# A change to a kernel

A Trainium2 kernel in raw Bass. Each change is traced through the code before it is run; then its result is given, and at the end why.

## The inputs

From the reference program:

~~~python
D_MODEL = 1024
BATCH = 1
SEQ = 1024
DEPTH = 1
POOL_WINDOWS = (2, 4, 8, 16)
N_POOL_GROUPS = len(POOL_WINDOWS)
POOL_WIDTH = D_MODEL
POOL_GROUP = POOL_WIDTH // N_POOL_GROUPS
HEAD_DIM = 64
N_Q_HEADS = D_MODEL // HEAD_DIM
N_KV_HEADS = 2
GQA_GROUP = N_Q_HEADS // N_KV_HEADS
WINDOW = 128
BLOCK = 128
ROPE_DIM = HEAD_DIM // 4
ROPE_THETA = 500000.0
Q_WIDTH = N_Q_HEADS * HEAD_DIM
KV_WIDTH = N_KV_HEADS * HEAD_DIM
D_FF = 2816
CONV_WIDTH = 3
EPS = 1e-6
IN_WIDTH = POOL_WIDTH + Q_WIDTH + 2 * KV_WIDTH + 2 * D_MODEL
DEPTH_2 = 2
CTX_LEN = 256
GRID_W = 64
Q_BLOCK = 128
ROPE_THETA_2 = 10000.0
NORM_EPS = 1e-6
N_MIXERS = 2
GQA_HEADS = 16
GQA_KV_HEADS = 4
GQA_GROUP_2 = GQA_HEADS // GQA_KV_HEADS
GQA_HEAD_DIM = 64
GQA_WIDTH = GQA_HEADS * GQA_HEAD_DIM
GQA_KV_WIDTH = GQA_KV_HEADS * GQA_HEAD_DIM
GQA_IN_COLS = 2 * GQA_KV_WIDTH + 2 * GQA_WIDTH
GQA_CTX_COLS = 2 * GQA_KV_WIDTH
MLA_HEADS = 16
MLA_NOPE = 64
MLA_ROPE = 32
MLA_V = 64
MLA_Q_LORA = 384
def setup_inputs(seed=0):
    out = dict(first_inputs(seed))
    for name, value in second_inputs(seed + 1).items():
        if name != "x":
            out[name + "_2"] = value
    return out
def setup_inputs(seed=0):
    import zlib
    import numpy as np
    out = dict(_drawn_inputs(seed))
    spreads = {}
    factors = {'b_gate': 2.956,
     'q_norm': 8.0,
     'k_norm': 8.0,
     'sinks': 8.0,
     'conv_b': 4.179,
     'ctx_2': 8.0,
     'c_ctx_2': 4.734,
     'l0_b_mod_2': 8.0,
     'l0_norm_2': 8.0,
     'l0_q_norm_2': 8.0,
     'l0_k_norm_2': 8.0,
     'l1_b_mod_2': 8.0,
     'l1_norm_2': 8.0,
     'l1_kv_a_norm_2': 8.0,
     'l1_q_a_norm_2': 8.0,
     'l1_w_q_b_2': 5.495,
     'l1_q_norm_2': 8.0,
     'l1_k_nope_norm_2': 8.0,
     'l1_k_rope_norm_2': 8.0}
    for name, (base, spread) in spreads.items():
        noise = np.random.default_rng([zlib.crc32(name.encode()), seed]).standard_normal(out[name].shape)
        drawn = base * np.exp(spread * noise) if base else spread * noise
        out[name] = __import__('jax').numpy.asarray(drawn.astype(out[name].dtype))
    for name, factor in factors.items():
        out[name] = (out[name] * factor).astype(out[name].dtype)
    return out
~~~

## The kernel

This version passes the check below. Parts that the changes do not touch are left out, as marked.

~~~python
from contextlib import ExitStack
import numpy as np
import concourse.bass as bass
from concourse import mybir
F32 = mybir.dt.float32
R32 = mybir.dt.float32r
I32 = mybir.dt.int32
ALU = mybir.AluOpType
ACT = mybir.ActivationFunctionType
AX = mybir.AxisListType
P = 128
D = 1024
KT = D // P
S = 1024
CTX = 256
N = S + CTX
C = 512
DFF = 2816
FT = DFF // P
# ... lines 20 to 34 left out
VEC_AT = {}
# ... lines 36 to 57 left out
class Stream:
    def __init__(self, spec, p0, u0):
        self.name, self.array, self.first, self.panels, self.cols, upp = spec
        self.units_of = {"kv": [2, 8], "l0_v": [7, 3], "l1_a": [2, 2, 2, 3, 3, 3], "l1_knv": [0] * 4, "l1_qg": [4, 2] * 8}.get(self.name) or [upp] * self.panels
        self.upp = upp
        self.p0, self.u0 = p0, u0
        self.units = sum(self.units_of)
# ... lines 65 to 75 left out
EVAC_CREDIT = 4
def mixed_program(nc, A, out):
    ctx = ExitStack()
    with ctx:
        def sem(name):
            return ctx.enter_context(nc.semaphore(name))
        def dram(name, shape):
            return nc.dram_tensor(name, shape, F32, kind="Internal").ap()
        class Scope:
            def __init__(self):
                self.stack = ExitStack()
            def sb(self, name, shape, dt=F32, side="left"):
                return self.stack.enter_context(nc.sbuf_tensor(name, shape, dt, side=side))
            def close(self):
                self.stack.close()
# ... lines 91 to 100 left out
        blocks = base.sb("blocks", [P, P], R32)
        zero = base.sb("zero", [P, 1])
        PBX = ctx.enter_context(nc.psum_tensor("PBX", [P, 3 * C], F32))
        PB = [PBX[:, b * C:b * C + C] for b in range(3)]
        PMX = ctx.enter_context(nc.psum_tensor("PMX", [P, 3 * C], F32))
        PD = [ctx.enter_context(nc.psum_tensor(f"PD{b}", [P, C], F32)) for b in range(2)]
        BANK = [PB[0][:, :], PB[1][:, :], PB[2][:, :], PMX[:, 0:C], PMX[:, C:2 * C], PMX[:, 2 * C:3 * C]]
        SIDE = [PD[0][:, :], PD[1][:, :]]
        def vec(name, k=0, rows=P):
            at = VEC_AT[name] + k
            return VEC[0:rows, at:at + 1]
# ... lines 112 to 134 left out
        def pairs(eng, count, body, peel=False):
            if peel:
                body(0, False)
            if count > 1 + peel:
                with eng.Fori(int(peel), count - 1) as i:
                    body(i, False)
            body(count - 1, True)
# ... lines 142 to 159 left out
        def split_hi(act, st, s, pair, used, idx, cols=None):
# ... lines 161 to 165 left out
        def split_lo(dve, st, s, idx, cols=None):
# ... lines 167 to 170 left out
        def next_hi(act, st, i, last, s):
            if not last:
                split_hi(act, st, s, i + (st.p0 // 2 + 1), i * (2 * st.upp) + (st.u0 + (s + 1) * st.upp),
                         i * 2 + 2 + s)
            else:
                split_hi(act, st.next, s, st.next.p0 // 2, st.u0 + sum(st.units_of[:st.panels - 1 + s]), s)
# ... lines 177 to 181 left out
        def split_stream(pool, st, norm=None, last_by_act=False):
            if norm is not None:
                norm.begin(pool)
            def body(i, last):
                for s in range(2):
                    if last and s and norm is not None:
                        for x in range(norm.nch - 1):
                            norm.add(pool, i, s, x)
                    if not last:
                        split_panel(pool, st, s, i + (st.p0 // 2 + 1), i * (2 * st.upp) + (st.u0 + (s + 1) * st.upp),
                                    i * 2 + 2 + s)
                    elif st.next is not None and not (s and (norm is not None or last_by_act)):
                        done = st.u0 + sum(st.units_of[:st.panels - 1 + s])
                        split_panel(pool, st.next, s, st.next.p0 // 2, done, s)
                    if norm is not None:
                        for x in range(norm.nch - 1 if last and s else 0, norm.nch):
                            norm.add(pool, i, s, x)
            pairs(pool, st.panels // 2, body)
        def ring_sp(sp, st, beside=None):
            def body(i, last):
                if beside is not None:
                    beside(i)
                load_next(sp, st, i, last)
# ... lines 205 to 218 left out
        def project(pe, st, chunks, HH, HL, banks, kt=KT, ready=None, beside=None, first=None, sums=None, tail=None):
# ... lines 220 to 262 left out
            def body(i, last):
                if first is not None and isinstance(i, int) and i == 0:
                    {"together": together, "last_k_after": last_k_after}[first]()
                    return
                for s in range(2):
                    pe.wait_ge(w_split, i * 2 + (SPLIT_CREDIT + st.p0 + s + 1))
                    for c, (o, n) in enumerate(chunks):
                        u = s * len(chunks) + c
                        unit_begin(pe, i * st.upp * 2 + (st.u0 + u), banks)
                        for k in range(kt):
                            if ready is not None and s == 0:
                                ready(c, k)
                            mm = product(s, c, k, u % banks)
                            if tail is not None and last and (u, k) == tail:
                                sums(0)
                        mm.then_inc(units_done, 1)
                if beside is not None:
                    beside(i)
            pairs(pe, st.panels // 2, body, peel=first is not None)
        def add_residual(dve, st, chunks, banks, gate=None, beside=None, to=None, norm=None):
            U = 2 * len(chunks)
# ... lines 284 to 286 left out
            def body(i, last):
                for u in range(U):
# ... lines 289 to 292 left out
                    ps = BANK[u % banks][:, 0:n]
# ... lines 294 to 363 left out
        norm_sems = [sem(f"norm_{x}") for x in ("squares", "sum", "rsqrt", "scaled", "hi", "lo")]
        norms_before = [0, 0]
        class Norm:
            def __init__(self, name, scope, chunks, gain, shift, HH, HL, src, first=0, kt=KT, dim=D, ring=4):
                self.RING = ring
                self.src, self.first, self.kt, self.dim = src, first, kt, dim
                self.chunks, self.gain, self.shift, self.HH, self.HL = chunks, gain, shift, HH, HL
                self.SQ = [scope.sb(f"{name}_sq{b}", [P, C]) for b in range(self.RING)]
                self.T = [scope.sb(f"{name}_t{b}", [P, C]) for b in range(2)]
                self.RS = [scope.sb(f"{name}_rs{b}", [P, C]) for b in range(2)]
                self.sq, self.acc, self.rs, self.t, self.hi, self.lo = norm_sems
                self.j0, self.c0 = norms_before
                norms_before[0] += len(chunks) * kt
                norms_before[1] += len(chunks)
# ... lines 378 to 443 left out
        ahead_sems = [sem(f"ahead_{x}") for x in ("squares", "added", "sums", "rsqrt", "scaled", "hi", "lo")]
        ahead_before = [0, 0, 1]
        class NormAhead:
            def __init__(self, st, chunks, gain, shift, T):
                self.st, self.chunks, self.gain, self.shift = st, chunks, gain, shift
                self.order = [2, 0, 1] if len(chunks) > st.upp else list(range(len(chunks)))
                self.nch = len(chunks)
                self.T = T
                self.sq, self.acc, self.sum, self.rs, self.t, self.hi, self.lo = ahead_sems
                self.j0, self.c0, self.a0 = ahead_before
                ahead_before[0] += KT * len(chunks)
                ahead_before[1] += len(chunks)
                ahead_before[2] += KT * len(chunks) + 1
            def into(self, HH, HL):
                self.HH, self.HL = HH, HL
            def act_squares(self, act):
                U, upp = 2 * self.nch, self.st.upp
# ... lines 461 to 468 left out
                def body(i, last):
                    for u in range(U):
                        if last and u == U - 1:
                            act.preload_act_table_set(LN_EXP)
                            self.act_rsqrt(act, 0)
                            next_hi(act, self.st, i, True, 1)
                        square(i, u)
                pairs(act, KT // 2, body)
            def begin(self, eng):
                if self.a0 == 1:
                    eng.sem_inc(self.acc, 1)
                eng.wait_ge(units_done, self.st.u0)
                eng.memset(ACC[:, :], 0.0).then_inc(self.acc, 1)
            def add(self, pool, i, s, x):
                U = 2 * self.nch
                u, c = s * self.nch + x, self.order[x]
                o, n = self.chunks[c]
                pool.wait_ge(self.sq, i * U + (self.j0 + u + 1))
                pool.wait_ge(self.acc, i * U + (self.a0 + u + 1))
                pool.tensor_tensor(ACC[:, o:o + n], ACC[:, o:o + n], SQ[u % 2][:, 0:n], ALU.add).then_inc(self.acc, 1)
            def pe_sum(self, pe, c):
                o, n = self.chunks[c]
                if c == 2:
                    pe.wait_ge(self.rs, 2 * self.c0 + 2)
                pe.wait_ge(self.acc, self.a0 + 1 + (KT - 1) * self.nch + self.order.index(c) + 1)
                pe.matmul(SIDE[c % 2][:, 0:n], ones[:, :].bitcast(F32), ACC[:, o:o + n], start=True, stop=True).then_inc(self.sum, 1)
            def act_rsqrt(self, act, c):
# ... lines 496 to 498 left out
                act.activation(r, SIDE[c % 2][:, 0:n], ACT.Ln, bias=EPS, scale=1.0 / D).then_inc(self.rs, 1)
                act.wait_ge(self.rs, 2 * (self.c0 + c) + 1)
                act.activation(r, r, ACT.Exp, scale=-0.5).then_inc(self.rs, 1)
# ... lines 502 to 511 left out
            def ready(self, pe):
                return lambda c, k: pe.wait_ge(self.lo, self.j0 + c * KT + k + 1)
            def dve(self, dve):
                for c, (o, n) in enumerate(self.chunks):
                    dve.wait_ge(self.rs, 2 * (self.c0 + c) + 2)
                    def low(k):
                        j = self.j0 + c * KT + k
                        dve.wait_ge(self.hi, j + 1)
                        dve.scalar_tensor_tensor(out=self.HL[:, k, o:o + n], in0=self.T[k % 2][:, 0:n],
                                                 scalar=self.shift(k, c), in1=self.HH[:, k, o:o + n].bitcast(F32),
                                                 op0=ALU.add, op1=ALU.subtract).then_inc(self.lo, 1)
                    for k in range(KT):
# ... lines 524 to 526 left out
                        dve.scalar_tensor_tensor(out=self.T[k % 2][:, 0:n], in0=X[:, k, o:o + n], scalar=self.gain(k, c),
                                                 in1=ACC[:, o:o + n], op0=ALU.mult, op1=ALU.mult).then_inc(self.t, 1)
# ... lines 529 to 534 left out
        HH = h1.sb("h1_hi", [P, KT, S], R32, "right")
        HL = h1.sb("h1_lo", [P, KT, S], R32, "right")
        rope1 = Scope()
        COS1 = rope1.sb("cos1", [P, S])
        SIN1 = rope1.sb("sin1", [P, S])
# ... lines 540 to 563 left out
        def pool_pe(pe):
            project(pe, STREAM["u"], CHUNKS_X, HH, HL, 4, ready=norm1.ready(pe), first="together")
            st = STREAM["pool"]
            for g in range(4):
                s = g % 2
                pe.wait_ge(w_split, SPLIT_CREDIT + st.p0 + g + 1)
# ... lines 570 to 579 left out
        def pool_act(act):
            st, sp_ = STREAM["u"], STREAM["pool"]
            def mixed(u):
                act.wait_ge(units_done, sp_.u0 + u + 1)
                tile = u // 2
                act.activation(MIX[:, tile, (u % 2) * C:(u % 2) * C + C], BANK[u % 4], ACT.Copy,
                               scale=vec("pool_scale", tile)).then_inc(unit_evac, 1)
            for j in range(8):
                if j:
                    act.wait_ge(pool_res, j)
                for c in range(2):
                    u = 2 * j + c
                    act.wait_ge(units_done, st.u0 + u + 1)
                    act.activation(UP[:, PAD + c * C:PAD + c * C + C], BANK[u % 4], ACT.Copy).then_inc(unit_evac, 1)
# ... lines 594 to 603 left out
        def pool_dve(dve):
# ... lines 605 to 609 left out
            for j in range(8):
                g = j // 2
                dve.wait_ge(unit_evac, EVAC_CREDIT + STREAM["u"].u0 + 2 * j + 2)
                src, dst, other, lo = UP, SA, SB, 0
                for d in range(g + 1):
                    step = 1 << d
                    lo += step
                    dve.tensor_tensor(dst[:, lo:], src[:, lo:], src[:, lo - step:PAD + S - step], ALU.add)\
                       .then_inc(pool_win, 1)
                    w_count += 1
                    dve.wait_ge(pool_win, w_count)
                    src, dst, other = dst, other, dst
                dve.tensor_tensor(src[:, PAD:2 * PAD], src[:, PAD:2 * PAD], CORR[:, g * PAD:(g + 1) * PAD], ALU.mult)\
                   .then_inc(pool_win, 1)
                w_count += 1
                dve.wait_ge(pool_win, w_count)
                res = SB if src is SA else SA
                dve.scalar_tensor_tensor(out=res[:, PAD:], in0=src[:, PAD:], scalar=1.0 / WINDOWS[g], in1=UP[:, PAD:],
                                         op0=ALU.mult, op1=ALU.subtract).then_inc(pool_res, 1)
                dve.wait_ge(pool_hi, j + 1)
                dve.tensor_tensor(POOLL[:, j, :], res[:, PAD:], POOLH[:, j, :].bitcast(F32), ALU.subtract)\
                   .then_inc(pool_lo, 1)
                dve.wait_ge(pool_lo, j + 1)
        class HeadBuffers:
# ... lines 634 to 652 stand in the diff
                act.wait_ge(self.split, j + (self.j0 + 1))
                r = self.rows
                act.activation(self.b.SQ[b][0:r, 0:n], ps, ACT.Square).then_inc(self.sq, 1)
                act.activation(self.b.ZG[b][0:r, 0:n], ps, ACT.Copy, scale=self.gain).then_inc(self.evacuated, 1)
            def scaled(self, j):
                return self.l0 + 2 * j + 1
            def act_square(self, act, j, b, ps, n):
                if j < 2:
                    act.wait_ge(self.split, j + (self.j0 + 1))
                act.activation(self.b.SQ[b][0:self.rows, 0:n], ps, ACT.Square).then_inc(self.sq, 1)
            def dve_scale_split(self, dve, ps, j, b, n, pair):
                r, B = self.rows, self.b
                t1 = B.T1[0:r, 0:n]
                dve.wait_ge(self.split, j + (self.j0 + 2))
                dve.wait_ge(self.rs, j * 2 + (2 * self.j0 + 2))
                dve.scalar_tensor_tensor(out=t1, in0=ps, scalar=self.gain, in1=B.RS[b][0:r, 0:n], op0=ALU.mult, op1=ALU.mult)\
                   .then_inc(self.link, 1)
                dve.wait_ge(self.link, self.scaled(j))
                dve.wait_ge(self.stored[b], pair * 32 + (16 * self.j0 + 32))
                dve.tensor_copy(B.QH[b][0:r, 0:n], t1).then_inc(self.link, 1)
                dve.wait_ge(self.link, self.scaled(j) + 1)
                dve.tensor_tensor(B.QL[b][0:r, 0:n], t1, B.QH[b][0:r, 0:n].bitcast(F32), ALU.subtract)\
                   .then_inc(self.split, 1)
            def act_scale(self, act, j, b, n):
                act.wait_ge(self.mean, j + (self.j0 + 1))
                r = self.b.RS[b][0:self.rows, 0:n]
                act.activation(r, SIDE[b][0:self.rows, 0:n], ACT.Ln, bias=EPS, scale=1.0 / self.dim).then_inc(self.rs, 1)
                act.wait_ge(self.rs, j * 2 + (2 * self.j0 + 1))
                act.activation(r, r, ACT.Exp, scale=-0.5).then_inc(self.rs, 1)
            def dve_finish(self, dve, evac, j, b, o, n, pair):
                r, B = self.rows, self.b
                zg, zs, t1 = B.ZG[b][0:r, 0:n], B.ZS[0:r, 0:n], B.T1[0:r, 0:n]
                step = [0]
                def link(ins):
                    step[0] += 1
                    ins.then_inc(self.link, 1)
                    dve.wait_ge(self.link, j * self.links + (self.l0 + step[0]))
                dve.wait_ge(self.evacuated, evac)
                dve.wait_ge(self.split, j + (self.j0 + 2))
                if self.tables:
                    cos, sin = self.tables
                    dve.tensor_tensor(t1, zg, cos[0:r, o:o + n], ALU.mult).then_inc(self.link, 1)
                    step[0] += 1
                    link(dve.stream_shuffle(zs, zg, self.mask))
                    link(dve.tensor_tensor(zs, zs, sin[0:r, o:o + n], ALU.mult))
                    link(dve.tensor_tensor(t1, t1, zs, ALU.add))
                dve.wait_ge(self.rs, j * 2 + (2 * self.j0 + 2))
                link(dve.tensor_tensor(t1, t1 if self.tables else zg, B.RS[b][0:r, 0:n], ALU.mult))
                dve.wait_ge(self.stored[b], pair * 32 + (16 * self.j0 + 32))
                link(dve.tensor_copy(B.QH[b][0:r, 0:n], t1))
# ... lines 703 to 711 stand in the diff
                    return
                dve.sem_inc(self.split, 2)
                for b in range(2):
                    dve.sem_inc(self.stored[b], 32)
            def sp_store(self, sp, j, b, dst_hi, dst_lo, rows, n):
                sp.wait_ge(self.split, j + (self.j0 + 3))
                sp.dma_start(dst_hi, self.b.QH[b][rows, 0:n].bitcast(F32)).then_inc(self.stored[b], 16)
                sp.dma_start(dst_lo, self.b.QL[b][rows, 0:n].bitcast(F32)).then_inc(self.stored[b], 16)
        def body_units(st, chunks, per_panel=1):
            return [(s, m, c, o, n) for s in range(2) for m in range(per_panel) for c, (o, n) in enumerate(chunks)]
        def lagged(eng, st, U, begin, finish, finish_first=False, after=None):
            begin(0, 0)
            def body(i, last):
                for u in range(1, U + 1):
                    if finish_first:
                        finish(i, u - 1)
                    if u < U or not last:
                        begin(i + u // U, u % U)
                    if after is not None and u < U and (u + 1) % (U // 2) == 0:
                        after(i, last, 2 * u // U)
# ... lines 732 to 757 stand in the diff
            U = len(units)
            def products(i, u):
                s, m, c, o, n = units[u]
                if m == 0 and c == 0:
                    pe.wait_ge(w_split, i * 2 + (SPLIT_CREDIT + st.p0 + s + 1))
                unit_begin(pe, i * U + (st.u0 + u), banks)
                ps = BANK[u % banks][0:width, 0:n]
                for k in range(kt):
                    if ready is not None and s == 0 and m == 0:
                        ready(c, k)
                    at = m * kt * width + k * width
# ... lines 769 to 775 stand in the diff
            def body(i, last):
                load_next(sp, st, i, last)
                for u, (s, m, c, o, n) in enumerate(units):
                    rows, hi, lo = stores(i, s, m, o, n)
                    hd.sp_store(sp, i * U + u, u % 2, hi, lo, rows, n)
            pairs(sp, st.panels // 2, body)
            total = st.panels * len(chunks) * per_panel
            for b in range(2):
                sp.wait_ge(hd.stored[b], 32 + 16 * (hd.j0 + total))
        class Values:
            def __init__(self, name, scope, width):
                self.width = width
                self.VH = [scope.sb(f"{name}_hi{b}", [P, width], R32) for b in range(2)]
                self.VL = [scope.sb(f"{name}_lo{b}", [P, width], R32) for b in range(2)]
                self.hi, self.stored = sem(f"{name}_hi"), [sem(f"{name}_stored{b}") for b in range(2)]
            def units(self, tiles, panels):
                return [(s, t) for s in range(panels) for t in range(tiles)]
            def pe(self, pe, st, first, panels, tiles, u_first, HH, HL, kt, banks):
                for j, (s, t) in enumerate(self.units(tiles, panels)):
                    slot = (first + s) % 2
                    if t == 0:
                        pe.wait_ge(w_split, SPLIT_CREDIT + st.p0 + first + s + 1)
                    unit_begin(pe, st.u0 + u_first + j, banks)
                    ps = BANK[(u_first + j) % banks][:, 0:self.width]
                    for k in range(kt):
                        w = slice(k * self.width, (k + 1) * self.width)
                        tok = slice(t * P, (t + 1) * P)
                        mm = split3(pe, ps, HH[:, k, tok], HL[:, k, tok], w_hi[slot][:, w], w_lo[slot][:, w],
                                    k == 0, k == kt - 1)
                    mm.then_inc(units_done, 1)
            def act(self, act, st, panels, tiles, u_first, banks):
                for j, _ in enumerate(self.units(tiles, panels)):
                    act.wait_ge(units_done, st.u0 + u_first + j + 1)
                    if j >= 2:
                        act.wait_ge(self.stored[j % 2], 32 * (j // 2))
                    act.activation(self.VH[j % 2][:, :], BANK[(u_first + j) % banks][:, 0:self.width], ACT.Copy).then_inc(self.hi, 1)
            def dve(self, dve, st, panels, tiles, u_first, banks):
                for j, _ in enumerate(self.units(tiles, panels)):
                    dve.wait_ge(self.hi, j + 1)
                    dve.tensor_tensor(self.VL[j % 2][:, :], BANK[(u_first + j) % banks][:, 0:self.width],
                                      self.VH[j % 2][:, :].bitcast(F32), ALU.subtract).then_inc(unit_evac, 1)
            def sp(self, sp, st, panels, tiles, u_first):
                for j, (s, t) in enumerate(self.units(tiles, panels)):
                    sp.wait_ge(unit_evac, EVAC_CREDIT + st.u0 + u_first + j + 1)
                    for d, v in ((vh_d, self.VH), (vl_d, self.VL)):
                        sp.dma_start(d[t, :, s * self.width:(s + 1) * self.width], v[j % 2][:, :].bitcast(F32))\
                          .then_inc(self.stored[j % 2], 16)
                n = tiles * panels
                for b in range(2):
                    sp.wait_ge(self.stored[b], 32 * ((n + 1 - b) // 2))
# ... lines 826 to 832 stand in the diff
        rope1.close()
        def rope1_sp(sp):
            sp.dma_start(POS_I[:, :], A["positions"][0, :].partition_broadcast(P)).then_inc(pos_loaded, 16)
        def rope1_dve(dve):
            count = [0]
            def link(ins):
                count[0] += 1
                ins.then_inc(rope_link, 1)
                dve.wait_ge(rope_link, count[0])
            magic = 1.5 * 2.0 ** 23
            two_pi = 2.0 * np.pi
            c1 = 6.28125
            c2 = float(np.float32(np.round((two_pi - c1) * 2.0 ** 20) / 2.0 ** 20))
            c3 = float(np.float32(two_pi - c1 - c2))
            dve.wait_ge(pos_loaded, 16)
            link(dve.tensor_copy(ANG[:, :], POS_I[:, :]))
            link(dve.tensor_scalar(ANG[:, :], ANG[:, :], vec("inv_freq"), None, ALU.mult))
            link(dve.tensor_scalar(TURN[:, :], ANG[:, :], 1.0 / two_pi, magic, ALU.mult, ALU.add))
            link(dve.tensor_scalar(TURN[:, :], TURN[:, :], magic, None, ALU.subtract))
            for c in (c1, c2, c3):
                link(dve.scalar_tensor_tensor(out=ANG[:, :], in0=TURN[:, :], scalar=-c, in1=ANG[:, :],
                                              op0=ALU.mult, op1=ALU.add))
            pi = float(np.nextafter(np.float32(np.pi), np.float32(0)))
            link(dve.tensor_scalar(COS1[:, :], ANG[:, :], two_pi / 4, None, ALU.add))
            link(dve.tensor_scalar(TURN[:, :], COS1[:, :], pi, -two_pi, ALU.is_gt, ALU.mult))
            link(dve.tensor_tensor(COS1[:, :], COS1[:, :], TURN[:, :], ALU.add))
            link(dve.tensor_scalar(COS1[:, :], COS1[:, :], pi, -pi, ALU.min, ALU.max))
            link(dve.tensor_scalar(ANG[:, :], ANG[:, :], pi, -pi, ALU.min, ALU.max))
        def rope1_sign(dve):
            dve.wait_ge(rope_sin, 2)
            dve.tensor_scalar(SIN1[:, :], SIN1[:, :], vec("sin_sign"), None, ALU.mult).then_inc(rope_link, 1)
            dve.wait_ge(rope_link, 13)
        def rope1_act(act):
            act.wait_ge(rope_link, 12)
            act.activation(COS1[:, :], COS1[:, :], ACT.Sin).then_inc(rope_sin, 1)
            act.activation(SIN1[:, :], ANG[:, :], ACT.Sin).then_inc(rope_sin, 1)
# ... lines 869 to 874 left out
        def kv1_sp(sp):
# ... lines 876 to 880 left out
            for b in range(2):
                sp.wait_ge(heads_k1.stored[b], 32 + 16 * (heads_k1.j0 + 2))
        def kv1_pe(pe):
            st = STREAM["kv"]
            pe.wait_ge(w_split, SPLIT_CREDIT + st.p0 + 1)
# ... lines 886 to 910 left out
        B = P
# ... lines 912 to 943 left out
        SQ = [x_scope.sb(f"norm_sq{b}", [P, C], side="right") for b in range(2)]
# ... lines 945 to 1117 left out
        def swa_act(act):
# ... lines 1119 to 1132 left out
            def row(K):
# ... lines 1134 to 1143 left out
                for h in range(2):
                    at = VEC_AT["sinks"] + 2 * p + h
# ... lines 1146 to 1212 left out
        def swa_dve(dve):
# ... lines 1214 to 1216 left out
            at = VEC_AT["sinks"]
# ... lines 1218 to 1222 left out
            def evac(m):
                p, attn, c = gate_kind(m)
                at = VEC_AT["b_gate"] + 8 * attn + p
                dve.wait_ge(units_done, GATES.u0 + m + 1)
                if m >= 2:
                    before, was_attn, _ = gate_kind(m - 2)
# ... lines 1229 to 1234 left out
            def gated(m):
                p, _, c = gate_kind(m)
# ... lines 1237 to 1258 left out
            def final(f):
# ... lines 1260 to 1267 left out
                T = swa_T[:, :, :].rearrange("p t s -> p (t s)")
# ... lines 1269 to 1320 left out
        class MixSplit:
            def __init__(self, name, scope, src, n):
                self.src, self.n = src, n
                self.H = scope.sb(f"{name}_hi", [P, KT, n], R32)
                self.L = scope.sb(f"{name}_lo", [P, KT, n], R32)
                self.hi, self.lo = sem(f"{name}_hi_done"), sem(f"{name}_lo_done")
# ... lines 1327 to 1334 left out
            def pe(self, pe, st, chunks, banks, sums=None, tail=None):
                project(pe, st, chunks, self.H, self.L, banks, ready=lambda c, k: pe.wait_ge(self.lo, k + 1),
                        sums=sums, tail=tail)
# ... lines 1338 to 1411 left out
        def ffn_dve(dve):
# ... lines 1413 to 1416 left out
            for g, (f0, nf) in enumerate(FFN_GROUPS):
                st = STREAM[f"up{g}"]
                with dve.Fori(0, nf) as i:
                    for s in range(2):
                        dve.wait_ge(unit_evac, i * 4 + (EVAC_CREDIT + st.u0 + 2 * s + 2))
                        dve.wait_ge(hidden, i * 3 + (3 * f0 + CR_HID))
                        at, col = VEC_AT["conv_w"], s * FT + f0
# ... lines 1424 to 1446 left out
        class SiluGates:
            def __init__(self, name, scope, st, chunks, banks):
                self.st, self.chunks, self.banks = st, chunks, banks
                self.U = 2 * len(chunks)
                self.before = st.first // 2 * 16
                self.G = [scope.sb(f"{name}{u}", [P, C]) for u in range(self.U)]
                self.stored = gate_stored
            def pe(self, pe, HH, HL, norm=None):
# ... lines 1455 to 1457 left out
                else:
                    project(pe, self.st, self.chunks, HH, HL, self.banks, ready=norm.ready(pe), first="together",
                            sums=lambda c: norm.pe_sum(pe, c))
# ... lines 1461 to 1471 left out
                def body(i, last):
                    load_next(sp, self.st, i, last)
                    for u in range(self.U):
                        s, c = divmod(u, len(self.chunks))
                        o, n = self.chunks[c]
                        sp.wait_ge(unit_evac, i * self.U + (EVAC_CREDIT + self.st.u0 + u + 1))
                        sp.dma_start(gate_d[bass.ds(i * 2 + (self.st.first + s), 1), :, o:o + n].rearrange("o p n -> (o p) n"),
                                     self.G[u][:, 0:n]).then_inc(self.stored[u], 16)
# ... lines 1480 to 1488 left out
        class Attention:
            LAG = 3
            def __init__(self, name, scope, chunks, keys, scale, layout, mix, first):
# ... lines 1492 to 1553 left out
                def body(i, last):
                    for k in range(lag, self.SB + lag):
                        if k < self.SB or not last:
                            step(i + k // self.SB, k % self.SB, last)
                        finish(i, k)
# ... lines 1559 to 1626 left out
            def pe(self, pe):
# ... lines 1628 to 1657 left out
                def scores(i, k):
                    q, c, t, first, _ = self.steps[k]
# ... lines 1660 to 1699 left out
            def act(self, act):
# ... lines 1701 to 1704 left out
                def row(i, q, c, g):
# ... lines 1706 to 1709 left out
                    act.activation(dst, self.BC[r:r + 1, 0:n], ACT.Copy).then_inc(self.row_done, 1)
                def probs(i, k, between):
# ... lines 1712 to 1719 left out
                    act.activation(self.PH[k % 4][:, 0:n], self.PF[k % 4][:, 0:n], ACT.Copy).then_inc(self.hi, 1)
                def rden(i, k):
# ... lines 1722 to 1728 left out
                    act.activation(self.RD[:, 0:n], self.RD[:, 0:n], ACT.Exp, scale=-1.0).then_inc(self.rden, 1)
# ... lines 1730 to 1738 left out
                def body(i, last):
                    for k in range(lag, SB + lag):
                        def reciprocal():
                            self.ended(rden, i, k, lags)
                        if k < SB or not last:
                            step(i + k // SB, k % SB, last, reciprocal)
                        else:
                            reciprocal()
                pairs(act, HEADS // 2, body)
            def low(self, eng, i, k):
                n = self.chunks[self.steps[k][1]][1]
                eng.wait_ge(self.hi, i * self.SB + (k + 1))
                eng.tensor_tensor(self.PL[k % 4][:, 0:n], self.PF[k % 4][:, 0:n], self.PH[k % 4][:, 0:n].bitcast(F32),
                                  ALU.subtract).then_inc(self.lo_dve if self.dve_lo(k) else self.lo_pool, 1)
            def pool(self, pool):
                pool.sem_inc(self.lo_pool, self.n_pool)
                def body(i, last):
                    for k in range(self.SB):
                        if not self.dve_lo(k):
                            self.low(pool, i, k)
                pairs(pool, HEADS // 2, body)
            def dve(self, dve):
# ... lines 1761 to 1777 left out
                def final(i, k):
# ... lines 1779 to 1789 left out
                    dve.tensor_tensor(m, self.T[h, 0:n], self.G[h, o:o + n], ALU.mult).then_inc(self.fin, 1)
# ... lines 1791 to 1799 left out
                            if t + len(self.tiles_of(c, t)) == self.chunks[c][1] // P:
                                diag(i, c, g, tile)
                    if k and self.dve_lo(k - 1):
                        self.low(dve, i, k - 1)
                self.run(dve, step, lambda i, k: self.ended(final, i, k, self.lags), max(self.lags))
        early0 = Scope()
        gqa_first = head_buffers("gqa", early0, 0, "gqa", N)
        lay0 = Scope()
        LH = lay0.sb("l0_hi", [P, KT, N], R32)
        LL = lay0.sb("l0_lo", [P, KT, N], R32)
        l0norm.into(LH, LL)
        TAB0 = [lay0.sb(f"l0_table{t}", [P, N]) for t in range(2)]
        tmp = Scope()
        gates0 = SiluGates("l0_gate1", tmp, STREAM["l0_g1"], CHUNKS_ALL, 6)
        tmp.close()
        tables_loaded = sem("tables_loaded")
# ... lines 1816 to 1823 stand in the diff
        gates1 = SiluGates("l0_gate2", tmp, STREAM["l0_g2"], CHUNKS_ALL, 6)
        tmp.close()
        lay0.close()
        def tables0_sp(sp):
            for t in range(2):
                sp.dma_start(TAB0[t][:, :], A["tables"][t, :, :]).then_inc(tables_loaded, 16)
        def l0q_sp(sp):
            heads_sp(sp, heads_q0, STREAM["l0_q"], CHUNKS_ALL,
                     lambda i, s, m, o, n: (slice(0, P), rows_of(qh_d, i * 256 + s * P, P, o, n),
                                            rows_of(ql_d, i * 256 + s * P, P, o, n)))
        def l0q_pe(pe):
            heads_pe(pe, heads_q0, STREAM["l0_q"], CHUNKS_ALL, 3, LH, LL)
        def l0q_act(act):
            heads_act(act, heads_q0, STREAM["l0_q"], CHUNKS_ALL, 3)
        def l0q_dve(dve):
            dve.wait_ge(tables_loaded, 32)
            heads_dve(dve, heads_q0, STREAM["l0_q"], CHUNKS_ALL)
        def l0k_sp(sp):
            heads_sp(sp, heads_k0, STREAM["l0_k"], CHUNKS_ALL,
                     lambda i, s, m, o, n: (slice(0, P), rows_of(kh_d, s * P, P, o, n), rows_of(kl_d, s * P, P, o, n)))
        def l0k_pe(pe):
            heads_pe(pe, heads_k0, STREAM["l0_k"], CHUNKS_ALL, 3, LH, LL)
        def l0k_act(act):
            heads_act(act, heads_k0, STREAM["l0_k"], CHUNKS_ALL, 3)
        def l0k_dve(dve):
            heads_dve(dve, heads_k0, STREAM["l0_k"], CHUNKS_ALL)
# ... lines 1850 to 1853 left out
        def l0v_pe(pe):
            st = STREAM["l0_v"]
            pe.wait_ge(unit_evac, EVAC_CREDIT + st.u0)
            for group in (range(0, 3), range(3, 6), range(6, NT)):
                for half in range(2):
                    if group[0] == 0:
                        pe.wait_ge(w_split, SPLIT_CREDIT + st.p0 + half + 1)
# ... lines 1861 to 1889 left out
            def body(i, last):
                mods_sp(sp, i * 2 + 16, mod_w0)
                load_next(sp, st, i, last)
                mods_sp(sp, i * 2 + 17, mod_w0)
# ... lines 1894 to 1948 left out
        hb1 = HeadBuffers("heads_l1", tmp)
# ... lines 1950 to 2047 left out
        def l1a_act(act):
            st = STREAM["l1_a"]
            def evac(u):
# ... lines 2051 to 2078 left out
        def knv_pe(pe):
# ... lines 2080 to 2096 left out
            def key(j):
# ... lines 2098 to 2106 left out
                for k in range(2):
                    at = m * 2 * P + k * P
# ... lines 2109 to 2127 left out
        def knv_act(act):
# ... lines 2129 to 2138 left out
            def scale(j):
# ... lines 2140 to 2233 left out
        def qg_sp(sp):
# ... lines 2235 to 2238 left out
            def body(i, last):
# ... lines 2240 to 2251 left out
                for u in range(4):
                    m, c = divmod(u, 2)
                    o, n = CHUNKS_X[c]
                    at = i * 192 + m * 96
# ... lines 2256 to 2265 left out
        def qg_pe(pe):
# ... lines 2267 to 2270 left out
            def body(i, last):
                def head(u):
# ... lines 2273 to 2277 left out
                    for k in range(3):
                        at = m * 288 + k * 96
# ... lines 2280 to 2295 left out
                def mean(u):
# ... lines 2297 to 2327 left out
            def body(i, last):
                act.preload_act_table_set(LN_EXP)
                for u in range(4):
                    act.wait_ge(units_done, i * 6 + (st.u0 + ((1, 2, 3, 4) if last else (1, 2, 3, 5))[u]))
                    heads_ql.act_raw(act, i * 4 + u, u % 2, BANK[u][0:96, :], C)
                    if u == 3 and not last:
                        split_hi(act, st, 0, i + (st.p0 // 2 + 1), i * 6 + (st.u0 + 5), i * 2 + 2, 576)
                    heads_ql.act_scale(act, i * 4 + u, u % 2, C)
                for c in range(2):
                    act.wait_ge(units_done, i * 6 + (st.u0 + ((5, 6) if last else (4, 6))[c]))
                    act.wait_ge(g1_stored[c], i * 16 + 16)
                    act.activation(G1[c][:, :], BANK[4 + c], ACT.Silu).then_inc(unit_evac, 1)
                if not last:
                    split_hi(act, st, 1, i + (st.p0 // 2 + 1), i * 6 + (st.u0 + 6), i * 2 + 3)
# ... lines 2342 to 2345 left out
            def body(i, last):
                for u in range(4):
                    o, n = CHUNKS_X[u % 2]
                    heads_ql.dve_finish(dve, i * 6 + (EVAC_CREDIT + st.u0 + u + 1), i * 4 + u, u % 2, o, n, i * 2 + u // 2)
                    if u >= 2 and not last:
                        split_lo(dve, st, u - 2, i * 2 + u, (576, 1024)[u - 2])
# ... lines 2352 to 2370 left out
            def body(i, last):
                load_next(sp, st, i, last)
                for u in range(4):
                    s, c = divmod(u, 2)
                    sp.wait_ge(unit_evac, i * 4 + (EVAC_CREDIT + st.u0 + u + 1))
                    sp.dma_start(out[bass.ds(i * 2 + s, 1), :, c * C:(c + 1) * C].rearrange("o p n -> (o p) n"),
                                 X2[:, bass.ds(i * 2 + s, 1), c * C:(c + 1) * C].rearrange("p o n -> p (o n)"))\
                      .then_inc(out_stored, 16)
# ... lines 2379 to 2382 left out
        def _(sp):
# ... lines 2384 to 2427 left out
        def _(act):
# ... lines 2429 to 2470 left out
        def _(dve):
# ... lines 2472 to 2521 left out
        def _(pe):
# ... lines 2523 to 2561 left out
        def _(pool):
# ... lines 2563 to 2589 left out
def _axial(rot):
# ... lines 2591 to 2595 left out
    cos = np.concatenate([np.cos(r), np.cos(r), np.cos(c), np.cos(c)])
# ... lines 2597 to 2627 left out
def _layout(a):
# ... lines 2629 to 2631 left out
    two = lambda v: np.concatenate([v, v])[:, None]
# ... lines 2633 to 2651 left out
    l0, l1 = a["l0_w_in_2"], a["l1_w_in_2"]
# ... lines 2653 to 2695 left out
~~~

## The check

Each version is built for the chip and then run in the instruction-level simulator with its race detector on. The run must end, and the outputs must be finite and agree with the reference within bounds. A version can fail by a data race, a semaphore race, a deadlock, NaN or inf, wrong values, a read of memory that it has not written, or a refusal by the build. The simulator fills memory that was never written with NaN and refuses most reads of bytes that still belong to an earlier tile.

## Change 1, to the kernel above

~~~diff
--- before.py
+++ after.py
@@ -634,19 +634,26 @@
             def __init__(self, name, scope):
                 def two(what, dt=F32):
                     return [scope.sb(f"{name}_{what}{b}", [P, C], dt) for b in range(2)]
-                self.ZG, self.SQ, self.RS = two("zg"), two("sq"), two("rs")
+                self.ZG = two("zg")
+                inner = Scope()
+                self.SQ, self.RS = [[inner.sb(f"{name}_{what}{b}", [P, C]) for b in range(2)] for what in ("sq", "rs")]
+                inner.close()
+                self.SQR, self.RSR = two("sq_low", R32), two("sq_high", R32)
                 self.QH, self.QL = two("qh", R32), two("ql", R32)
                 self.ZS, self.T1 = scope.sb(f"{name}_zs", [P, C]), scope.sb(f"{name}_t1", [P, C])
         head_sems = [sem(f"heads_{x}") for x in ("squares", "mean", "rsqrt", "link", "split", "stored0", "stored1")]
-        heads_before = [0, 0]
+        squares_split = sem("heads_squares_split")
+        heads_before = [0, 0, 0, 0]
         class Heads:
-            def __init__(self, units, bufs, rows, dim, gain, sums, tables, mask, evacuated=None):
+            def __init__(self, units, bufs, rows, dim, gain, sums, tables, mask, evacuated=None, split_squares=False):
                 self.evacuated = unit_evac if evacuated is None else evacuated
                 self.b, self.rows, self.dim, self.gain, self.sums = bufs, rows, dim, gain, sums
                 self.tables, self.mask = tables, mask
                 self.links = 6 if tables else 2
                 (self.sq, self.mean, self.rs, self.link, self.split, *self.stored) = head_sems
-                self.j0, self.l0 = heads_before
+                self.j0, self.l0, self.s0, self.p0 = heads_before
+                heads_before[2] += units * (2 if split_squares else 1)
+                heads_before[3] += units if split_squares else 0
                 heads_before[0] += units
                 heads_before[1] += units * self.links
             def act_raw(self, act, j, b, ps, n):
@@ -703,9 +710,52 @@
                 dve.tensor_tensor(B.QL[b][0:r, 0:n], t1, B.QH[b][0:r, 0:n].bitcast(F32), ALU.subtract)\
                    .then_inc(self.split, 1)
             def pe_mean(self, pe, j, b, n):
-                pe.wait_ge(self.sq, j + (self.j0 + 1))
+                pe.wait_ge(self.sq, j + (self.s0 + 1))
                 r = self.rows
                 pe.matmul(SIDE[b][0:r, 0:n], self.sums.bitcast(F32), self.b.SQ[b][0:r, 0:n], start=True, stop=True)\
+                  .then_inc(self.mean, 1)
+            def act_begin(self, act, j, b, ps, n):
+                act.wait_ge(self.split, j + (self.j0 + 1))
+                act.activation(self.b.SQ[b][:, 0:n], ps, ACT.Square).then_inc(self.sq, 1)
+            def act_halves(self, act, j, b, ps, n):
+                act.activation(self.b.ZG[b][:, 0:n], ps, ACT.Copy, scale=self.gain).then_inc(self.evacuated, 1)
+                act.wait_ge(self.sq, j * 2 + (self.s0 + 1))
+                act.activation(self.b.RSR[b][:, 0:n], self.b.SQ[b][:, 0:n], ACT.Copy).then_inc(self.sq, 1)
+            def act_high(self, act, j, b, n, pair):
+                act.wait_ge(self.link, j * self.links + (self.l0 + 5))
+                act.wait_ge(self.stored[b], pair * 32 + (16 * self.j0 + 32))
+                act.activation(self.b.QH[b][:, 0:n], self.b.T1[:, 0:n], ACT.Copy).then_inc(self.link, 1)
+            def dve_squares_low(self, dve, j, b, n):
+                dve.wait_ge(self.sq, j * 2 + (self.s0 + 2))
+                sq = self.b.SQ[b][:, 0:n]
+                dve.tensor_tensor(self.b.SQR[b][:, 0:n], sq, self.b.RS[b][:, 0:n], ALU.subtract).then_inc(squares_split, 1)
+            def dve_cos(self, dve, evac, j, b, o, n):
+                dve.wait_ge(self.evacuated, evac)
+                dve.wait_ge(self.link, j * self.links + self.l0)
+                dve.tensor_tensor(self.b.T1[:, 0:n], self.b.ZG[b][:, 0:n], self.tables[0][:, o:o + n], ALU.mult)\
+                   .then_inc(self.link, 1)
+            def dve_rotate(self, dve, j, b, o, n):
+                zs, t1 = self.b.ZS[:, 0:n], self.b.T1[:, 0:n]
+                at = self.l0 + 1
+                dve.stream_shuffle(zs, self.b.ZG[b][:, 0:n], self.mask).then_inc(self.link, 1)
+                dve.wait_ge(self.link, j * self.links + (at + 1))
+                dve.tensor_tensor(zs, zs, self.tables[1][:, o:o + n], ALU.mult).then_inc(self.link, 1)
+                dve.wait_ge(self.link, j * self.links + (at + 2))
+                dve.tensor_tensor(t1, t1, zs, ALU.add).then_inc(self.link, 1)
+                dve.wait_ge(self.link, j * self.links + (at + 3))
+            def dve_scaled(self, dve, j, b, n):
+                t1 = self.b.T1[:, 0:n]
+                dve.wait_ge(self.rs, j * 2 + (2 * self.j0 + 2))
+                dve.tensor_tensor(t1, t1, self.b.RS[b][:, 0:n], ALU.mult).then_inc(self.link, 1)
+            def dve_low(self, dve, j, b, n, pair):
+                dve.wait_ge(self.link, j * self.links + (self.l0 + 6))
+                dve.wait_ge(self.stored[b], pair * 32 + (16 * self.j0 + 32))
+                dve.tensor_tensor(self.b.QL[b][:, 0:n], self.b.T1[:, 0:n], self.b.QH[b][:, 0:n].bitcast(F32), ALU.subtract)\
+                   .then_inc(self.split, 1)
+            def pe_mean_halves(self, pe, j, b, n):
+                pe.wait_ge(squares_split, j + (self.p0 + 1))
+                pe.matmul(SIDE[b][:, 0:n], self.sums, self.b.RSR[b][:, 0:n], start=True, stop=False)
+                pe.matmul(SIDE[b][:, 0:n], self.sums, self.b.SQR[b][:, 0:n], start=False, stop=True)\
                   .then_inc(self.mean, 1)
             def begin(self, dve):
                 if self.j0:
@@ -732,26 +782,50 @@
                     if not finish_first:
                         finish(i, u - 1)
             pairs(eng, st.panels // 2, body)
-        def heads_act(act, hd, st, chunks, banks, per_panel=1):
+        def heads_act(act, hd, st, chunks, banks):
             act.preload_act_table_set(LN_EXP)
-            units = body_units(st, chunks, per_panel)
+            units = body_units(st, chunks)
             U = len(units)
             def begin(i, u):
-                n = units[u][4]
                 act.wait_ge(units_done, i * U + (st.u0 + u + 1))
-                hd.act_raw(act, i * U + u, u % 2, BANK[u % banks][0:hd.rows, 0:n], n)
-            lagged(act, st, U, begin, lambda i, u: hd.act_scale(act, i * U + u, u % 2, units[u][4]), finish_first=True,
-                   after=lambda i, last, s: next_hi(act, st, i, last, s))
-        def heads_dve(dve, hd, st, chunks, per_panel=1):
-            units = body_units(st, chunks, per_panel)
+                hd.act_begin(act, i * U + u, u % 2, BANK[u % banks][:, 0:units[u][4]], units[u][4])
+            def halves(i, u):
+                hd.act_halves(act, i * U + u, u % 2, BANK[u % banks][:, 0:units[u][4]], units[u][4])
+            begin(0, 0)
+            halves(0, 0)
+            def body(i, last):
+                for u in range(U):
+                    n, more = units[u][4], u + 1 < U or not last
+                    hd.act_scale(act, i * U + u, u % 2, n)
+                    if more:
+                        begin(i + (u + 1) // U, (u + 1) % U)
+                    hd.act_high(act, i * U + u, u % 2, n, i * (U // 2) + u // 2)
+                    if more:
+                        halves(i + (u + 1) // U, (u + 1) % U)
+                    if u + 1 < U and (u + 2) % (U // 2) == 0:
+                        next_hi(act, st, i, last, 2 * (u + 1) // U)
+            pairs(act, st.panels // 2, body)
+        def heads_dve(dve, hd, st, chunks):
+            units = body_units(st, chunks)
             U = len(units)
             hd.begin(dve)
+            def cos(i, u):
+                hd.dve_cos(dve, i * U + (EVAC_CREDIT + st.u0 + u + 1), i * U + u, u % 2, units[u][3], units[u][4])
+            def squares(i, u):
+                hd.dve_squares_low(dve, i * U + u, u % 2, units[u][4])
+            cos(0, 0)
+            squares(0, 0)
             def body(i, last):
                 for u in range(U):
+                    o, n = units[u][3:]
+                    hd.dve_rotate(dve, i * U + u, u % 2, o, n)
+                    hd.dve_scaled(dve, i * U + u, u % 2, n)
                     if (u + 1) % (U // 2) == 0:
                         next_lo(dve, st, i, last, 2 * u // U)
-                    hd.dve_finish(dve, i * U + (EVAC_CREDIT + st.u0 + u + 1), i * U + u, u % 2, units[u][3], units[u][4],
-                                  i * (U // 2) + u // 2)
+                    hd.dve_low(dve, i * U + u, u % 2, n, i * (U // 2) + u // 2)
+                    if u + 1 < U or not last:
+                        cos(i + (u + 1) // U, (u + 1) % U)
+                        squares(i + (u + 1) // U, (u + 1) % U)
             pairs(dve, st.panels // 2, body)
         def heads_pe(pe, hd, st, chunks, banks, HH, HL, kt=KT, per_panel=1, width=P, ready=None):
             units = body_units(st, chunks, per_panel)
@@ -769,7 +843,7 @@
                     mm = split3(pe, ps, w_hi[s][:, at:at + width], w_lo[s][:, at:at + width],
                                 HH[:, k, o:o + n], HL[:, k, o:o + n], k == 0, k == kt - 1)
                 mm.then_inc(units_done, 1)
-            lagged(pe, st, U, products, lambda i, u: hd.pe_mean(pe, i * U + u, u % 2, units[u][4]))
+            lagged(pe, st, U, products, lambda i, u: hd.pe_mean_halves(pe, i * U + u, u % 2, units[u][4]))
         def heads_sp(sp, hd, st, chunks, stores, per_panel=1):
             units = body_units(st, chunks, per_panel)
             U = len(units)
@@ -826,7 +900,7 @@
         q1 = Scope()
         hb1 = HeadBuffers("heads1", q1)
         MASK1 = [(r + 8 if r % 16 < 8 else r - 8) for r in range(32)]
-        heads_q1 = Heads(16, hb1, P, 64, vec("q_gain"), blocks[:, :], (COS1, SIN1), MASK1)
+        heads_q1 = Heads(16, hb1, P, 64, vec("q_gain"), blocks[:, :], (COS1, SIN1), MASK1, split_squares=True)
         heads_k1 = Heads(2, hb1, P, 64, vec("k_gain"), blocks[:, :], (COS1, SIN1), MASK1)
         values1 = Values("v1", q1, P)
         q1.close()
@@ -1816,8 +1890,8 @@
         tmp = Scope()
         hb0 = HeadBuffers("heads0", tmp)
         MASK_GQA = [r ^ 16 for r in range(32)]
-        heads_q0 = Heads(24, hb0, P, 64, vec("l0_q_gain"), blocks[:, :], TAB0, MASK_GQA)
-        heads_k0 = Heads(6, hb0, P, 64, vec("l0_k_gain"), blocks[:, :], TAB0, MASK_GQA)
+        heads_q0 = Heads(24, hb0, P, 64, vec("l0_q_gain"), blocks[:, :], TAB0, MASK_GQA, split_squares=True)
+        heads_k0 = Heads(6, hb0, P, 64, vec("l0_k_gain"), blocks[:, :], TAB0, MASK_GQA, split_squares=True)
         tmp.close()
         tmp = Scope()
         values0 = Values("l0v", tmp, 256)
~~~

### Trace

1. The diff, hunk by hunk.
- `HeadBuffers`: `SQ` and `RS` come from an inner scope that closes. `SQR`, `RSR` (R32) follow.
- Semaphores: `squares_split` is new. `heads_before` gains `s0` (counts on `sq`) and `p0` (counts on `squares_split`).
- `Heads`: `pe_mean` waits from `s0`. New methods split the head work among ACT, DVE and PE.
- `heads_act`, `heads_dve`: one-unit lookahead, and `per_panel` is gone. ACT now writes `QH`.
- `heads_pe`: calls `pe_mean_halves`.
- `heads_q1`, `heads_q0`, `heads_k0` get `split_squares=True`; `heads_k1` does not.

2. Addresses. After `ZG`, the inner scope places sq0, sq1, rs0, rs1, each 512*4 = 2048 bytes per partition. After `inner.close()`, `two("sq_low", R32)` takes the two sq places and `two("sq_high", R32)` the two rs places. So `SQR[b]` is `SQ[b]`, and `RSR[b]` is `RS[b]`. Is `RS[b]` in `dve_squares_low` unwritten? No: `act_halves` writes those bytes as `RSR[b]`. Subtraction then replaces the square in place with its low part. The space total does not grow.

3. Operands. The two new matmuls take `self.sums` (`blocks`, declared R32) and R32 moving tiles written under R32 names by ACT and DVE. All are in SBUF, with 512 or 256 columns into `SIDE[b]`, one bank. `start=True, stop=False` and then `start=False, stop=True` form one group. High plus low against the `blocks` matrix keeps nearly all of the square. The write of `blocks` is left out.

4. `sq` for q1, s0=0. Unit 0: `act_begin` gives 1, `act_halves` waits 1 and gives 2, DVE waits 2. Unit 7 in the middle: 15, then 16. Unit 15: 31, 32. k1 has s0=32 and its `pe_mean` waits 33 for j=0, the right count with one square per unit. q0 adds 48 and k0 adds 12 while `j0` still advances by units, so later heads remain consistent through `s0`. `squares_split` gives 1..16 for q1, then p0=16 for q0 and 40 for k0.

5. Reuse of the pair buffers. `act_begin` for j waits `split` at j+j0+1. With the initial 2, that means units through j-2 are finished. `dve_low(j-2)` follows `rs(j-2)`, which follows `mean(j-2)` and both PE reads. So the new square, `ZG[b]` and `RSR[b]` all have their old readers behind them. In the same unit, `act_scale` overwrites `RS[b]` only after `mean`, which rests on the second matmul. PE matmuls complete in order, and the DVE read precedes through `squares_split`.

6. `link`, six per unit. For j=0, cos, shuffle, sine product, sum and scale give 1 to 5, and ACT's `act_high` gives 6. Waits: 2 before the sine product, 3 before the sum (this includes cos), 4 before scaling, 5 on ACT, 6 in `dve_low`. For j=1, `dve_cos` waits 6. For j=15 it waits 90 and the unit ends at 96, which is k1's `l0`. The two-engine count is well ordered, because DVE issues cos only after ACT's increment is in.

7. `QH[b]` is now written by ACT. `act_high` waits `stored[b]` at pair*32+16*j0+32. For q1 j=2 that is 64: the initial 32 plus both DMAs of unit 0. Those DMAs waited on `split`, hence on `dve_low(0)`, the other reader of `QH[0]`. `dve_low` has the same wait for `QL`. Both are closed.

8. Could the engines block each other? PE does products(0), products(1), mean(0). ACT does begin(0), halves(0), scale(0), begin(1), high(0), halves(1). DVE does cos(0), squares(0), rotate(0), scaled(0), low(0), cos(1), squares(1). Mean(0) needs squares(0), which needs only halves(0). Begin(1) needs products(1), already before mean(0), and `split` 2. High(0) needs scaled(0), which needs rs(0). Low(0) needs high(0). A middle unit j has begin(j+1) waiting for low(j-1), which DVE issues before rotate(j). Banks also free up: products(j+1) needs a unit at least three back, whose halves are past.

9. Weight splits. For U=4, `next_hi` comes at u=0 with s=0 and at u=2 with s=1, after begin(1) and begin(3), as in the earlier `after`. DVE's `next_lo` comes at u=1 and u=3. For U=6 ACT has u=1 and 4, DVE u=2 and 5. ACT is always a unit ahead. The bodies are partly left out, but `used` matches the units already waited for. The last trip skips begin, halves, cos and squares under `more` and its DVE twin.

10. `T1` is the one single buffer with a changed guard. Formerly `dve_finish` waited `split` at j+j0+2, which included the previous unit's subtraction. `dve_cos` now waits `evacuated` and `link` only. Neither covers completion of `dve_low(j-1)`, which reads `T1` immediately before cos(j) writes it. ACT's read in `act_high(j-1)` is covered by `link`. What remains is a read followed by a write on one Vector queue. The Trainium skill's VectorE page calls that queue strict FIFO, says the next unheld operation may start early, and measures stale results for read-after-write, not for an early read destroyed by a later write. In its 1x or 2x_1P modes `tensor_tensor` streams in order, so the later writes trail the earlier reads. Whether the race detector asks for a semaphore here is not shown. This place stays open as a risk.

11. Same-engine read-after-write places. `act_halves` waits for the square's `sq` increment. `dve_scaled` follows the wait at l0+4. `dve_low` follows ACT's sixth link. `ZS` is rewritten only after the former sum was waited for. No such read lacks its wait.

12. The boundary with k1 and l0. k1's ordinary path still waits `split` before `T1` and before `SQ`. Earlier tenants of the `RS` bytes meet their first write sooner, in halves(0), directly after `ZG` is written. Their release waits are left out, so nothing is concluded from them. The printed `heads_act` callers pass no `per_panel`.

13. Weighing. Counts, aliasing, lookahead and dtypes agree on every trip run. The riskiest new access is cos(j) writing `T1` behind `dve_low(j-1)`. ACT's share is closed by `dve.wait_ge(self.link, j * self.links + self.l0)`, and the DVE share rests on queue order alone. A pass is the forecast, with a data race on `T1` as the main alternative.

Verdict before the run: it passes the check (chance of passing: 62 in 100).

### Result

The version read memory that it had not written, or went out of bounds.

~~~text
RuntimeError: Attempt to read data for sbuf tensor heads1_rs0 (id: 49) accessed memory that's potentially conflicting with
  - heads1_sq_high0 (line 88, 
~~~

## Trying a fix

The message says that a read through `heads1_rs0` (id 49) met bytes that may belong to `heads1_sq_high0`; it is cut after "(line 88, ". `inner.close()` frees the `RS` bytes and `two("sq_high", R32)` takes them for `RSR`. `act_halves` writes them as `RSR[b]`, then the changed line in `dve_squares_low` reads them as `RS[b]`. Step 2 counted them as written, but the write was made under the other name. A repair must read the high half under the name that wrote it. Other `SQ` and `RS` reads follow a write under their own name, and both matmuls read `RSR` and `SQR`. The patch also closes step 10's open place: `dve_cos` waits on `link` alone, a count `dve_low(j-1)` had already awaited, so its read of `T1` is not covered.

~~~diff
--- before.py
+++ after.py
@@ -729,8 +729,10 @@
                 dve.wait_ge(self.sq, j * 2 + (self.s0 + 2))
                 sq = self.b.SQ[b][:, 0:n]
-                dve.tensor_tensor(self.b.SQR[b][:, 0:n], sq, self.b.RS[b][:, 0:n], ALU.subtract).then_inc(squares_split, 1)
+                dve.tensor_tensor(self.b.SQR[b][:, 0:n], sq, self.b.RSR[b][:, 0:n].bitcast(F32), ALU.subtract)\
+                   .then_inc(squares_split, 1)
             def dve_cos(self, dve, evac, j, b, o, n):
                 dve.wait_ge(self.evacuated, evac)
                 dve.wait_ge(self.link, j * self.links + self.l0)
+                dve.wait_ge(self.split, j + (self.j0 + 2))
                 dve.tensor_tensor(self.b.T1[:, 0:n], self.b.ZG[b][:, 0:n], self.tables[0][:, o:o + n], ALU.mult)\
                    .then_inc(self.link, 1)
~~~

The subtraction now reads the tensor that ACT wrote last, with the same bytes and value, and `bitcast(F32)` matches the other high-half reads. The added wait needs `split` at `j + j0 + 2`, which `dve_low(j-1)` reaches before `cos(j)` in the same queue, so no cycle arises. No space or count changes. What weighs against it is the order with earlier tenants of the shared bytes in left-out lines, and the later alternation of `SQ` with `SQR` and `RS` with `RSR`. Chance of passing: 83 in 100.

The patched version passed the check.

The pass confirms the read through `RSR` as the cure. The changed read takes the same bytes as before, so for the reported fault the patch only quiets the check and mends no value. The added `split` wait was never run without its neighbour, so its need is unproven; it gives up any start of `cos(j)` before `dve_low(j-1)` completes. The `link` wait in `dve_cos` was redundant already, since `dve_low(j-1)` had awaited the same count on the same queue. "`dve_cos` waits on `link` alone" is false: it also waits for `evacuated`. The patched version was not run on a chip.

## Why change 1 failed

The deciding rule is the stated check: it refuses most reads of bytes that still belong to another tile, and a bitcast of the owning tile satisfies it. Before the change `RS` came from `two("rs")` with bytes of its own, and PE read the whole square, so no high half existed. A chip would not be harmed by this fault: the bytes are written and `sq` orders the read.

The trace in hindsight. Step 2 went wrong. It asked whether `RS[b]` was unwritten and closed with "No: `act_halves` writes those bytes as `RSR[b]`", which assumes that equal bytes suffice under any name, although the step had just shown both names on one address. Step 13 repeated the error by counting aliasing among the things that "agree on every trip run".

Step 10 left open the write of `T1` behind `dve_low(j-1)`. The patched version has a wait for it: `split` starts at 2, so `j + (self.j0 + 2)` includes `dve_low(j-1)`, which itself waited for `act_high(j-1)`. Whether the old wait alone would have been reported was not run. Step 10 also credits strict FIFO to the VectorE page of the Trainium skill; the TensorE and PSUM pages state it, and queue order alone is not completion.

To carry over. When a change lays a second set of tiles over a closed scope, list for every read the name of the last write to those bytes; most reads under the old name are refused while the last write was under the new one, even with correct semaphores and identical bytes.
